# A change to a kernel

A Trainium2 kernel in raw Bass. Each change is traced through the code before it is run; then its result is given, and at the end why.

## The inputs

From the reference program:

~~~python
D_MODEL = 1024
BATCH = 1
SEQ = 256
DEPTH = 1
MIX_WIDTH = D_MODEL
MLA_WIDTH = MIX_WIDTH // 2
RET_WIDTH = MIX_WIDTH - MLA_WIDTH
MLA_HEADS = 4
MLA_NOPE_DIM = 128
MLA_ROPE_DIM = 64
MLA_QK_DIM = MLA_NOPE_DIM + MLA_ROPE_DIM
MLA_V_DIM = MLA_WIDTH // MLA_HEADS
MLA_Q_RANK = 256
MLA_KV_RANK = 128
Q_BLOCK = 128
RET_HEADS = 4
RET_HEAD_DIM = RET_WIDTH // RET_HEADS
RET_CHUNK = 128
MEM_TOKENS = 256
CROSS_HEADS = 4
CROSS_HEAD_DIM = D_MODEL // CROSS_HEADS
N_GROUPS = 4
EXPERTS_PER_GROUP = 8
N_EXPERTS = N_GROUPS * EXPERTS_PER_GROUP
TOP_K = 2
EXPERT_FF = 256
ROPE_BASE = 10000.0
EPS = 1e-6
NEG_INF = -1e30
IN_SPLITS = (MLA_Q_RANK, MLA_KV_RANK, MLA_ROPE_DIM, RET_WIDTH, RET_WIDTH, RET_WIDTH, RET_WIDTH)
IN_COLS = sum(IN_SPLITS)
D_RNN = D_MODEL
RG_HEADS = 4
RG_BLOCK = D_RNN // RG_HEADS
RG_C = 8.0
CONV4_WIDTH = 4
D_CONV = D_MODEL
CONV3_WIDTH = 3
D_FF = ((8 * D_MODEL + 3 * 256 - 1) // (3 * 256)) * 256
PLE_DIM = 256
W_IN = sum(IN_SPLITS_2)
def setup_inputs(seed=0):
    out = dict(first_inputs(seed))
    for name, value in second_inputs(seed + 1).items():
        if name != "x":
            out[name + "_2"] = value
    return out
def setup_inputs(seed=0):
    import zlib
    import numpy as np
    out = dict(_drawn_inputs(seed))
    spreads = {}
    factors = {'mla_q_norm_g': 7.698,
     'mla_kv_norm_g': 8.0,
     'mla_q_qk_g': 8.0,
     'mla_k_qk_g': 8.0,
     'ret_gn_g': 12.741,
     'cross_norm_g': 8.0,
     'mem_norm_g': 4.609,
     'cross_q_qk_g': 4.7,
     'cross_k_qk_g': 5.085,
     'b_rg_r_2': 200.0,
     'b_rg_i_2': 200.0,
     'g_ple_2': 200.0,
     'moe_norm_g': 8.0,
     'router_b_group': 8.0,
     'router_b_expert': 8.0,
     'g_mix_2': 8.0,
     'conv4_b_2': 64.0,
     'w_rg_r_2': 64.0,
     'w_rg_i_2': 38.0,
     'lru_lambda_2': 50.064,
     'g_ffn_2': 47.667,
     'p_2': 8.0,
     'conv4_w_2': 8.0,
     'w_ple_gate_2': 8.0,
     'w_ple_2': 8.0}
    for name, (base, spread) in spreads.items():
        noise = np.random.default_rng([zlib.crc32(name.encode()), seed]).standard_normal(out[name].shape)
        drawn = base * np.exp(spread * noise) if base else spread * noise
        out[name] = __import__('jax').numpy.asarray(drawn.astype(out[name].dtype))
    for name, factor in factors.items():
        out[name] = (out[name] * factor).astype(out[name].dtype)
    return out
~~~

## The kernel

This version passes the check below. Parts that the changes do not touch are left out, as marked.

~~~python
from contextlib import ExitStack
import numpy as np
import concourse.bass as bass
from concourse import mybir
F32 = mybir.dt.float32
F32R = mybir.dt.float32r
I32 = mybir.dt.int32
ALU = mybir.AluOpType
ACT = mybir.ActivationFunctionType
AX = mybir.AxisListType.X
P = 128
D = 1024
T = 2
KD = D // P
EPS = 1e-6
SLOT = 2048
RING = 3
HEADS = 4
NOPE, ROPE, QK = 128, 64, 192
CROSS = 256
GROUPS, PER_GROUP = 4, 8
EXPERTS = GROUPS * PER_GROUP
# ... lines 23 to 27 left out
VEC_ROWS = (4 + 3 + 4) * KD
def constants():
    ident = np.eye(P, dtype=np.float32)
# ... lines 31 to 46 left out
CONST_COLS = P + 2 * P + HEADS * 2 * P + 96 + PER_GROUP
def two_pi_parts():
    left, parts = 2 * np.pi, []
    for _ in range(3):
        unit = 2.0 ** (np.floor(np.log2(left)) - 7)
# ... lines 52 to 57 left out
def program(nc, a, out, ctx):
    def sb(name, shape, dt=F32):
        return ctx.enter_context(nc.sbuf_tensor(name, shape, dt))
    sems = {}
    def sem(name):
        if name not in sems:
            sems[name] = ctx.enter_context(nc.semaphore(name))
        return sems[name]
    bank = [ctx.enter_context(nc.psum_tensor(f"bank{b}", [P, 512], F32)) for b in range(8)]
# ... lines 67 to 70 left out
    xs = sb("xs", [P, T, D])
# ... lines 72 to 77 left out
    const = sb("const", [P, CONST_COLS])
    ident = const[:, 0:P]
# ... lines 80 to 83 left out
    norm_g = sb("norm_g", [P, 7, KD])
    MEM_G, ATTN_G, CROSS_G, MOE_G, MIX_G, FFN_G, PLE_G = range(7)
# ... lines 86 to 99 left out
    vec = sb("vec", [P, VEC_ROWS])
    conv4_w = vec[:, 0:4 * KD]
    conv3_w = vec[:, 4 * KD:7 * KD]
    conv4_b, half_br, half_bi, lam = (vec[:, (7 + n) * KD:(8 + n) * KD] for n in range(4))
    softplus2 = sb("softplus2", [P, KD])
    sums, inverse, rstd = (sb(n, [P, T]) for n in ("sums", "inverse", "rstd"))
# ... lines 106 to 113 left out
    exps = sb("exps", [P, T, GROUPS + PER_GROUP])
    route = sb("route", [P, 9, T * EXPERTS])
# ... lines 116 to 121 stand in the diff
    attention_memory = ExitStack()
    arena_words = 16896 + 384
# ... lines 124 to 131 left out
    v_cross = part(T * D).rearrange("p (t n) -> p t n", t=T)
    angle = v_cross.rearrange("p t n -> p (t n)")[:, 0:4 * T * 96].rearrange("p (s n) -> p s n", s=4)
    share1 = part(T * D)
    k_cross = share1.rearrange("p (t n) -> p t n", t=T)
# ... lines 136 to 169 left out
    mT_hi, mT_lo = rb("mT_hi", [P, KD, 2 * P], F32R), rb("mT_lo", [P, KD, 2 * P], F32R)
# ... lines 171 to 177 left out
    before = []
# ... lines 179 to 195 left out
    U_MOE = len(before)
    U_HEADS = U_MOE + 3 * EXPERTS
    UNITS_HEAD = 9
    U_OUT2 = U_HEADS + UNITS_HEAD * HEADS
# ... lines 200 to 213 left out
    def count(u0, per=0, i=0):
        return i * per + u0 if per else u0
    def slot_uses(u0, per=0, i=0):
        return i * (16 * per // RING) + 16 * (u0 // RING + 1) if per else 16 * (u0 // RING + 1)
    landed = [sem(f"weights_landed{s}") for s in range(RING)]
    hi_ready, lo_ready, unit_done = sem("w_hi_ready"), sem("w_lo_ready"), sem("unit_done")
    def load_unit(sp, src, cols, u0, per=0, i=0):
        if u0 >= RING:
            sp.wait_ge(hi_ready, count(u0 - RING + 1, per, i))
            sp.wait_ge(lo_ready, count(u0 - RING + 1, per, i))
        s = u0 % RING
        dst = stage[:, s, 0:cols]
        if len(src.shape) == 3:
            dst = dst.rearrange("p (k n) -> p k n", k=src.shape[1])
        sp.dma_start(dst, src).then_inc(landed[s], 16)
    def split_hi(act, cols, u0, per=0, i=0):
        s = u0 % RING
        act.wait_ge(landed[s], slot_uses(u0, per, i))
        if u0 >= RING:
            act.wait_ge(unit_done, count(u0 - RING + 1, per, i))
        nc.scalar.activation(w_hi[:, s, 0:cols], stage[:, s, 0:cols], ACT.Copy).then_inc(hi_ready, 1)
    def split_lo(dve, cols, u0, per=0, i=0):
        s = u0 % RING
# ... lines 237 to 243 stand in the diff
                + ["s0", "s1", "s2", "pT0", "pT1", "pT2", "o0", "o1"]
                + [f"cat{n}" for n in range(4)] + [f"crossq{n}" for n in range(4)]
                + [f"{w}{n}" for w in ("qc", "cs", "cp", "co") for n in range(4)]
                + [f"catc{n}" for n in range(4)] + [f"moe{n}" for n in range(4)] + ["router"]
                + [f"mix{n}" for n in range(4)] + [f"ffn{n}" for n in range(4)]
                + ["pT"] + [f"ple{n}" for n in range(4)])
    where = {name: (4 + n % 4, n // 4) for n, name in enumerate(products)}
    filled = [sem(f"bank{b}_filled") for b in range(4, 8)]
    freed = [sem(f"bank{b}_freed") for b in range(4, 8)]
    def to_fill(pe, name):
        b, g = where[name]
# ... lines 255 to 257 left out
    def fills(ins, name):
        ins.then_inc(filled[where[name][0] - 4], 1)
    def product(eng, name):
        b, g = where[name]
        eng.wait_ge(filled[b - 4], g + 1)
        return bank[b]
    def frees(ins, name):
        ins.then_inc(freed[where[name][0] - 4], 1)
    def been_read(eng, name):
        b, g = where[name]
# ... lines 268 to 276 stand in the diff
        (vec_in[7 * KD:8 * KD], a["conv4_b_2"][0].rearrange("(k p) -> k p", p=P)),
        (vec_in[8 * KD:9 * KD], a["b_rg_r_2"][0].rearrange("h (k p) -> (h k) p", p=P)),
# ... lines 279 to 288 left out
    for n, g in enumerate(("mla_q_qk_g", "mla_k_qk_g")):
        small_loads.append((nope_g[:, n:n + 1], a[g][0, 0:NOPE].rearrange("(p k) -> p k", k=1)))
        small_loads.append((rope_g[:, n], a[g][:, NOPE:QK].to_broadcast([P, ROPE])))
    for n, g in enumerate(("cross_q_qk_g", "cross_k_qk_g")):
        for k in range(2):
            small_loads.append((cqk_g[:, n, k:k + 1], a[g][0, P * k:P * k + P].rearrange("(p k) -> p k", k=1)))
    for t in range(T):
        small_loads.append((pos_i[:, t:t + 1], a["positions"][0, P * t:P * t + P].rearrange("(p k) -> p k", k=1)))
    chunk_freed = [sem("pair0_freed"), sem("pair1_freed")]
    (C_K, C_V, C_LAT, C_RQ, C_RK, C_RV, C_UQ, C_UKV, C_RG, C_OUT, C_CQ, C_CO, C_OUT2, C_PLE, C_GATE) = (
# ... lines 299 to 311 left out
    def routing(dve, then):
        tt, ts, stt = nc.vector.tensor_tensor, nc.vector.tensor_scalar, nc.vector.scalar_tensor_tensor
# ... lines 314 to 350 left out
        then(stt(bias, hot1, -3e38, bias, ALU.mult, ALU.add))
        first_of_largest(hot2, bias, best, PER_GROUP)
        then(tt(hot1, hot1, hot2, ALU.add))
# ... lines 354 to 369 left out
        then(ts(ee, ee, 0.5, None, ALU.mult))
        then(tt(gates[:].rearrange("p t (g e) -> p t g e", g=GROUPS), ee.unsqueeze(2).to_broadcast([P, T, GROUPS, PER_GROUP]),
                group_hot.unsqueeze(3).to_broadcast([P, T, GROUPS, PER_GROUP]), ALU.mult))
# ... lines 373 to 379 stand in the diff
        for u in range(2, U_MOE):
            load_unit(sp, *before[u], u)
        def swiglu_loads(gate_of, up_of, down_of, base, steps):
            load_unit(sp, gate_of(0), 2048, base)
            load_unit(sp, up_of(0), 2048, base + 1)
            with sp.Fori(0, steps - 1) as i:
                load_unit(sp, gate_of(i + 1), 2048, base + 2, 3, i)
                load_unit(sp, up_of(i + 1), 2048, base + 3, 3, i)
                load_unit(sp, down_of(i), 2048, base + 4, 3, i)
            load_unit(sp, down_of(steps - 1), 2048, base + 3 * steps - 1)
# ... lines 390 to 395 left out
        with sp.Fori(0, HEADS) as h:
            for j, group in enumerate((0, 1, 3, 4, 2)):
                load_unit(sp, w_in2[:, :, bass.ds(h * 256 + group * D, 256)], 2048, U_HEADS + j, UNITS_HEAD, h)
            for j in range(2):
                src = rg[j][bass.ds(h, 1)].rearrange("h p k n -> p (h k) n")
                load_unit(sp, src, 512, U_HEADS + 5 + j, UNITS_HEAD, h)
            for j, group in enumerate((5, 6)):
                load_unit(sp, w_in2[:, :, bass.ds(h * 256 + group * D, 256)], 2048, U_HEADS + 7 + j, UNITS_HEAD, h)
        for n, unit in enumerate(middle):
            load_unit(sp, *unit, U_OUT2 + n)
# ... lines 406 to 409 left out
        for n, unit in enumerate(last):
            load_unit(sp, *unit, U_PLE + n)
        for t in range(T):
            sp.wait_ge(sem("result"), t + 1)
            sp.dma_start(out[0].rearrange("(t p) d -> p t d", p=P)[:, t], xs[:, t]).then_inc(sem("stored"), 16)
# ... lines 415 to 426 stand in the diff
        def then(ins):
            chain[0] += 1
            ins.then_inc(sem("act_chain"), 1)
            act.wait_ge(sem("act_chain"), chain[0])
        split = [0]
        def splits_to(u):
# ... lines 433 to 448 stand in the diff
                if gain is None:
                    ins = nc.scalar.activation(xT_hi[:, 2 * n:2 * n + 2].rearrange("p k t -> p (k t)"), b[:, :], ACT.Copy)
                else:
                    for j in range(2):
                        k = 2 * n + j
# ... lines 454 to 463 stand in the diff
                ins = nc.scalar.activation(flat3(hidden[:])[:, 0:width], src_of(m), ACT.Square, accum_out=head_sums[:, m:m + 1])
                if m < n - 1:
                    then(ins)
            ins.then_inc(sem(name + "_sums"), 1)
        def copy_to(dst, name, rows=P, **kw):
            b = product(act, name)
            n = int(np.prod(dst.shape[1:]))
            src = b[0:rows, 0:n]
# ... lines 472 to 484 stand in the diff
        act.wait_ge(sem("angles_turned"), 1)
        nc.scalar.activation(trig[:, 0].rearrange("p t n -> p (t n)"), angle[:, 2], ACT.Sin).then_inc(sem("trig"), 1)
        been_read(act, "vec")
        then(nc.scalar.activation(lam_t[:, 0], lam, ACT.Abs))
        nc.scalar.activation(lam_t[:, 1], lam_t[:, 0], ACT.Exp, scale=-1.0).then_inc(sem("lambda_exp"), 1)
        nc.scalar.activation(r_hi[:], r_w[:], ACT.Copy).then_inc(sem("router_hi"), 1)
        for c in range(2):
            splits_to(2 * c + 4)
            act.wait_ge(unit_done, 2 * c + 2)
            for t in range(T):
                ins = nc.scalar.activation(k_cross[:, t, 512 * c:512 * c + 512], pair(C_K + c)[t][:, :], ACT.Copy)
# ... lines 496 to 498 left out
        head_squares(lambda m: k_cross[:, m // 4, 256 * (m % 4):256 * (m % 4) + 256], 8, 256, "kc")
        root(head_rstd[:, 0:8], head_inv[:, 0:8], "kc_inverse").then_inc(sem("kc_rstd"), 1)
        for c in range(2):
            splits_to(2 * c + 8)
            act.wait_ge(unit_done, 2 * c + 6)
            for t in range(T):
# ... lines 505 to 513 stand in the diff
            frees(ins, f"kc{n}")
        high_parts("attn", ATTN_G)
        splits_to(U_LAT + 4)
        act.wait_ge(unit_done, U_LAT + 2)
        for t in range(T):
            ins = nc.scalar.activation(latent[:, t], pair(C_LAT)[t][:, 0:448], ACT.Copy)
        ins.then_inc(chunk_freed[C_LAT % 2], 1)
        chunk_read(act, C_LAT)
        for m in range(4):
            src = latent[:, m % 2, 0:256] if m < 2 else latent[:, m % 2, 256:384]
            ins = nc.scalar.activation(hidden[:, 0, 0:src.shape[1]], src, ACT.Square, accum_out=lat_sums[:, m:m + 1])
# ... lines 525 to 527 left out
        root(lat_rstd[:], lat_inv[:], "lat_inverse").then_inc(sem("lat_rstd"), 1)
        def wide_copy(c, u, dst, name=None):
            act.wait_ge(unit_done, u + 1)
            for t in range(T):
                ins = nc.scalar.activation(dst[:, t], pair(c)[t][:, :], ACT.Copy)
            ins.then_inc(chunk_freed[c % 2], 1)
        splits_to(U_RK + 2)
# ... lines 535 to 566 left out
        root(head_rstd[:], head_inv[:], "qk_inverse").then_inc(sem("qk_rstd"), 1)
        root(gn_rstd[:], gn_inv[:], "gn_inverse").then_inc(sem("gn_rstd"), 1)
        splits_to(U_OUT + 2)
        act.wait_ge(unit_done, U_RG + 2)
        for t in range(T):
            nc.scalar.activation(r_gate[:, t], pair(C_RG)[t][:, :], ACT.Tanh, scale=0.5).then_inc(sem("rg_tanh"), 1)
        for w, dst, dst_r in ((0, qT_n, qT_r), (1, kT_n, kT_r)):
# ... lines 574 to 580 left out
        for m in range(8):
            part_ = scores[:, 128 * m:128 * m + 128] if m < 4 else scores[:, 512 + 256 * (m - 4):768 + 256 * (m - 4)]
            nc.scalar.activation(part_, part_, ACT.Exp, bias=neg_top[:, m:m + 1], scale=QK ** -0.5,
                                 accum_out=exp_sum[:, m:m + 1]).then_inc(sem("exped"), 1)
# ... lines 585 to 595 left out
        root(head_rstd[:, 0:8], head_inv[:, 0:8], "qc_inverse").then_inc(sem("qc_rstd"), 1)
# ... lines 597 to 618 left out
        def swiglu(name, base, steps):
            def tanhs(e):
                act.wait_ge(unit_done, up_done(base, e))
                for t in range(T):
                    nc.scalar.activation(silu_t[:, t], bank[4 + t][:, 0:FF], ACT.Tanh, scale=0.5).then_inc(sem(name + "_tanh"), 1)
            def high(e):
                act.wait_ge(sem(name + "_turned"), e + 1)
                nc.scalar.activation(aT_hi[:].rearrange("p k t -> p (k t)"), bank[6][:, :], ACT.Copy).then_inc(sem(name + "_aT_hi"), 1)
# ... lines 627 to 642 left out
        splits_to(U_HEADS + 2)
        norm(x, [("x_moe", 4)], "mix", MIX_G)
        with act.Fori(0, HEADS) as h:
            def unit(j):
                split_hi(act, 512 if j in (5, 6) else SLOT, U_HEADS + j, UNITS_HEAD, h)
            def done(j):
                act.wait_ge(unit_done, h * UNITS_HEAD + (U_HEADS + j + 1))
            def blocks(b):
                return b[:, :].rearrange("p (f t) -> p f t", f=2)
            unit(2)
            done(0)
            nc.scalar.activation(xpad[:, :, 3:259], blocks(bank[0]), ACT.Copy).then_inc(sem("rx_copied"), 1)
            unit(3)
            done(1)
            nc.scalar.activation(y_sq[:], bank[1][:, :], ACT.Square)
            nc.scalar.activation(y_in[:], bank[1][:, :], ACT.Copy).then_inc(sem("y_copied"), 1)
            act.wait_ge(sem("conv4_done"), h + 1)
            nc.scalar.activation(rx_hi[:], rx[:].rearrange("p f t -> p (f t)"), ACT.Copy).then_inc(sem("rx_hi"), 1)
            unit(4)
            done(2)
            nc.scalar.activation(c_in[:], bank[2][:, :], ACT.Copy).then_inc(sem("c_copied"), 1)
            act.wait_ge(sem("gelu_inner"), h + 1)
            nc.scalar.activation(y_tanh[:], y_sq[:], ACT.Tanh, scale=float(np.sqrt(2 / np.pi))).then_inc(sem("gelu_tanh"), 1)
# ... lines 666 to 672 stand in the diff
            act.wait_ge(sem("r_tanh"), h * 2 + 2)
# ... lines 674 to 687 stand in the diff
            done(8)
            nc.scalar.activation(gc_tanh[:], bank[6][:, :], ACT.Tanh, scale=0.5).then_inc(sem("gc_tanh"), 1)
            act.wait_ge(sem("merged"), h + 1)
            nc.scalar.activation(flat3(mT_hi[:])[:, bass.ds(h * 512, 512)], merged[:], ACT.Copy, scale=0.5).then_inc(sem("mT_hi"), 1)
        split[0] = U_OUT2 + 2
        splits_to(U_FFN + 2)
        norm(x, [("x_rnn", 2)], "ffn", FFN_G)
        swiglu("ffn", U_FFN, STEPS_FFN)
        split[0] = U_PLE
        splits_to(U_PLE + 2)
        copy_to(aT_hi[:], "pT").then_inc(sem("pT_hi"), 1)
        norm(x, [("x_ffn", 4)], "ple", PLE_G)
        act.wait_ge(unit_done, U_PLE + 1)
        for c in range(2):
            for t in range(T):
                ins = nc.scalar.activation(embed[:, t, 512 * c:512 * c + 512], pair(C_PLE + c)[t][:, :], ACT.Copy)
            ins.then_inc(chunk_freed[(C_PLE + c) % 2], 1)
        for c in range(2):
            splits_to(min(U_END, U_PLE + 2 * c + 5))
            act.wait_ge(unit_done, U_PLE + 2 * c + 3)
# ... lines 708 to 716 stand in the diff
        def then(ins):
            chain[0] += 1
            ins.then_inc(sem("dve_chain"), 1)
            dve.wait_ge(sem("dve_chain"), chain[0])
        split = [0]
        def splits_to(u):
            while split[0] < u:
                split_lo(dve, cols_of(split[0]), split[0])
                split[0] += 1
        tt, ts, stt = nc.vector.tensor_tensor, nc.vector.tensor_scalar, nc.vector.scalar_tensor_tensor
        def inverse_of(dst, src, width, ready, n, signal):
            dve.wait_ge(sem(ready), n)
            then(ts(dst, src, 1.0 / width, EPS, ALU.mult, ALU.add))
            nc.vector.reciprocal(dst, dst).then_inc(sem(signal), 1)
        def low_half(name, j, lo, hi, gain):
            b = bank[where[name][0]]
            return stt(lo, b[:, 256 * j:256 * j + 256], gain, hi.bitcast(F32), ALU.mult, ALU.subtract)
        def low_parts(name, gain):
            for n in range(4):
                dve.wait_ge(sem(name + "_hi"), n + 1)
                b = bank[where[f"{name}{n}"][0]]
                if gain is None:
                    ins = tt(flat3(xT_lo[:, 2 * n:2 * n + 2]), b[:, :], flat3(xT_hi[:, 2 * n:2 * n + 2]).bitcast(F32), ALU.subtract)
                else:
                    for j in range(2):
# ... lines 742 to 749 stand in the diff
            cos, sin = (trig[:, w, :, lo:hi].unsqueeze(2).to_broadcast([P, T, HEADS, n]) for w in (0, 1))
            x1, x2 = src[:, :, :, 0:n], src[:, :, :, n:2 * n]
# ... lines 752 to 755 left out
            tt(dst[:, :, :, 0:n], dst[:, :, :, 0:n], ta, ALU.subtract)
            return tt(dst[:, :, :, n:2 * n], dst[:, :, :, n:2 * n], tb, ALU.add)
# ... lines 758 to 764 stand in the diff
        for t in range(T):
            ins = ts(angle[:, 0, 96 * t:96 * t + 96], inv_freq, pos_f[:, t:t + 1], None, ALU.mult)
        then(ins)
        then(ts(angle[:, 3], angle[:, 0], float(np.float32(1 / (2 * np.pi))), MAGIC, ALU.mult, ALU.add))
        then(ts(angle[:, 3], angle[:, 3], MAGIC, None, ALU.subtract))
# ... lines 770 to 776 stand in the diff
        y, z, w, s = (lam_t[:, n] for n in (1, 2, 3, 4))
        then(ts(z, y, 2.0, None, ALU.add))
# ... lines 779 to 781 left out
        then(ts(s, w, 1.0 / 19, None, ALU.mult))
        for n in range(8, 0, -1):
            then(stt(s, s, 1.0 / (2 * n + 1), w, ALU.add, ALU.mult))
        then(stt(s, s, 1.0, z, ALU.add, ALU.mult))
        then(ts(softplus2[:], lam, -1.0, 0.0, ALU.mult, ALU.max))
        then(stt(softplus2[:], s, 2.0, softplus2[:], ALU.mult, ALU.add))
        then(ts(softplus2[:], softplus2[:], 2.0, None, ALU.mult))
        ts(half_br, half_br, 0.5, None, ALU.mult)
        then(ts(half_bi, half_bi, 0.5, None, ALU.mult))
        dve.wait_ge(sem("router_hi"), 1)
        tt(r_lo[:], r_w[:], r_hi[:].bitcast(F32), ALU.subtract).then_inc(sem("router_lo"), 1)
        splits_to(6)
        inverse_of(head_inv[:, 0:8], head_sums[:, 0:8], CROSS, "kc_sums", 1, "kc_inverse")
        dve.wait_ge(sem("kc_rstd"), 1)
        for m in range(8):
            part_ = k_cross[:, m // 4, 256 * (m % 4):256 * (m % 4) + 256]
# ... lines 798 to 804 stand in the diff
        then(ts(lat_inv[:, 2:4], lat_sums[:, 2:4], 1.0 / 128, EPS, ALU.mult, ALU.add))
        nc.vector.reciprocal(lat_inv[:], lat_inv[:]).then_inc(sem("lat_inverse"), 1)
        dve.wait_ge(sem("lat_rstd"), 1)
        for t in range(T):
            ts(latent[:, t, 0:256], latent[:, t, 0:256], lat_rstd[:, t:t + 1], None, ALU.mult)
            ins = ts(latent[:, t, 256:384], latent[:, t, 256:384], lat_rstd[:, 2 + t:3 + t], None, ALU.mult)
        ins.then_inc(sem("lat_scaled"), 1)
        splits_to(U_RK + 2)
# ... lines 813 to 822 left out
        splits_to(U_RV + 2)
# ... lines 824 to 826 left out
        splits_to(U_RG + 1)
# ... lines 828 to 853 left out
        for w, v in enumerate((q_mla, k_mla)):
            positions = v[:, :, :, NOPE:QK]
            gain = rope_g[:, w].unsqueeze(1).unsqueeze(1).to_broadcast([P, T, HEADS, ROPE])
# ... lines 857 to 869 left out
        for t in range(T):
            stt(xs[:, t, 512:1024], xs[:, t, 512:1024], 0.5, gn_g[:], ALU.mult, ALU.mult).then_inc(sem("gn_gained"), 1)
# ... lines 872 to 876 left out
        for t in range(T):
            tt(xs[:, t, 512:1024], xs[:, t, 512:1024], r_gate[:, t], ALU.mult).then_inc(sem("cat_scaled"), 1)
# ... lines 879 to 881 left out
        for n in (1, 2):
            b = product(dve, f"s{n}")
            frees(tt(scores[:, 512 * n:512 * n + 512].rearrange("p (h k) -> p h k", h=2), b[:, :].rearrange("p (h k) -> p h k", h=2),
                     mask.unsqueeze(1).to_broadcast([P, 2, 2 * P]), ALU.add), f"s{n}")
        for n in range(3):
            been_read(dve, f"s{n}")
        nc.vector.tensor_reduce(top[:, 0:4], scores[:, 0:512].rearrange("p (h k) -> p h k", h=4), AX, ALU.max)
        then(nc.vector.tensor_reduce(top[:, 4:8], scores[:, 512:1536].rearrange("p (h k) -> p h k", h=4), AX, ALU.max))
        ts(neg_top[:, 0:8], top[:, 0:8], -(QK ** -0.5), None, ALU.mult).then_inc(sem("masked"), 1)
        dve.wait_ge(sem("exped"), 8)
        then(nc.vector.reciprocal(exp_inv[:, 0:8], exp_sum[:, 0:8]))
        for t in range(T):
            b = product(dve, f"o{t}")
            ins = tt(xs[:, t, 0:512].rearrange("p (h d) -> p h d", h=HEADS), b[:, :].rearrange("p (h d) -> p h d", h=HEADS),
                     exp_inv[:, 4 * t:4 * t + 4].unsqueeze(2).to_broadcast([P, HEADS, P]), ALU.mult)
            frees(ins, f"o{t}")
        low_parts("cat", None)
        splits_to(U_CQ + 2)
        def add_chunks(chunk, u, signal):
            for c in range(2):
                dve.wait_ge(unit_done, u + 2 * c + 2)
                for t in range(T):
                    dst = x[:, t, 512 * c:512 * c + 512]
# ... lines 905 to 911 stand in the diff
        for m in range(8):
            part_ = q_cross[:, m // 4, 256 * (m % 4):256 * (m % 4) + 256]
            ins = ts(part_, part_, head_rstd[:, m:m + 1], None, ALU.mult)
        ins.then_inc(sem("qc_scaled"), 1)
        for n in range(4):
            b = product(dve, f"cs{n}")
            then(nc.vector.tensor_reduce(top[:, 2 * n:2 * n + 2], b[:, :].rearrange("p (h k) -> p h k", h=2), AX, ALU.max))
            ts(neg_top[:, 2 * n:2 * n + 2], top[:, 2 * n:2 * n + 2], -(CROSS ** -0.5), None, ALU.mult).then_inc(sem("cross_top"), 1)
        for n in range(4):
            been_read(dve, f"cs{n}")
        then(nc.vector.reciprocal(exp_inv[:, 0:8], exp_sum[:, 0:8]))
        for n in range(4):
            t, pair_of = n // 2, n % 2
            b = product(dve, f"co{n}")
            ins = tt(xs[:, t, 512 * pair_of:512 * pair_of + 512].rearrange("p (h d) -> p h d", h=2),
                     b[:, :].rearrange("p (h d) -> p h d", h=2),
                     exp_inv[:, 2 * n:2 * n + 2].unsqueeze(2).to_broadcast([P, 2, CROSS]), ALU.mult)
            frees(ins, f"co{n}")
# ... lines 930 to 936 stand in the diff
                for t in range(T):
                    dve.wait_ge(sem(name + "_tanh"), e * 2 + (t + 1))
                    stt(silu_g[:, t], silu_t[:, t], 1.0, bank[4 + t][:, 0:FF], ALU.add, ALU.mult).then_inc(sem(name + "_silu"), 1)
# ... lines 940 to 946 left out
            def step(i, first=False):
                if not first:
                    split_lo(dve, SLOT, base + 1, 3, i)
                split_lo(dve, SLOT, base + 2, 3, i)
                hiddens(i)
                split_lo(dve, SLOT, base + 3, 3, i)
# ... lines 953 to 956 left out
            split_lo(dve, SLOT, base + 1 + 3 * (steps - 1))
            hiddens(steps - 1)
            low(steps - 1)
            split_lo(dve, SLOT, base + 3 * steps - 1)
        def add_down(last_unit, signal):
            dve.wait_ge(unit_done, last_unit + 1)
            for n in range(4):
                dst = x[:, n % 2, 512 * (n // 2):512 * (n // 2) + 512]
                tt(dst, dst, bank[n][:, :], ALU.add).then_inc(sem(signal), 1)
        swiglu("moe", U_MOE, EXPERTS, lambda t, e: gates[:, t, bass.ds(e, 1)])
# ... lines 967 to 973 stand in the diff
        with dve.Fori(0, HEADS) as h:
            links = [0]
# ... lines 976 to 979 left out
            def unit(j):
                split_lo(dve, 512 if j in (5, 6) else SLOT, U_HEADS + j, UNITS_HEAD, h)
            def done(j):
                dve.wait_ge(unit_done, h * UNITS_HEAD + (U_HEADS + j + 1))
            def col(v, tap, f):
                return v[:, bass.ds(h * 2 + (tap * KD + f), 1)]
            unit(2)
            dve.wait_ge(sem("rx_copied"), h + 1)
            for f in range(2):
                ins = ts(rx[:, f], xpad[:, f, 0:256], col(conv4_w, 0, f), col(conv4_b, 0, f), ALU.mult, ALU.add)
            for tap in range(1, 4):
                link(ins)
                for f in range(2):
                    ins = stt(rx[:, f], xpad[:, f, tap:tap + 256], col(conv4_w, tap, f), rx[:, f], ALU.mult, ALU.add)
            ins.then_inc(sem("conv4_done"), 1)
            unit(3)
            dve.wait_ge(sem("y_copied"), h + 1)
            link(ts(y_sq[:], y_sq[:], 0.044715, 1.0, ALU.mult, ALU.add))
# ... lines 998 to 1000 left out
            unit(4)
            unit(5)
            dve.wait_ge(sem("gelu_tanh"), h + 1)
            link(stt(y_in[:], y_tanh[:], 1.0, y_in[:], ALU.add, ALU.mult))
            dve.wait_ge(sem("c_copied"), h + 1)
            done(3)
# ... lines 1007 to 1009 left out
            for f in range(2):
                ins = ts(conv3[:, f], cpad[:, f, 0:256], col(conv3_w, 0, f), None, ALU.mult)
            for tap in range(1, 3):
                link(ins)
                for f in range(2):
                    ins = stt(conv3[:, f], cpad[:, f, tap:tap + 256], col(conv3_w, tap, f), conv3[:, f], ALU.mult, ALU.add)
            link(ins)
            unit(6)
            done(4)
            y_conv = conv3[:].rearrange("p f t -> p (f t)")
# ... lines 1020 to 1025 stand in the diff
            link(nc.vector.reciprocal(q_inv[:], q_inv[:]))
            ts(decay_a[:], q_inv[:], 2.0, -1.0, ALU.mult, ALU.add)
            dve.wait_ge(sem("i_tanh"), h * 2 + 2)
            stt(u_in[:], i_tanh[:].rearrange("p f t -> p (f t)"), 1.0, rx[:].rearrange("p f t -> p (f t)"), ALU.add, ALU.mult)
# ... lines 1030 to 1032 left out
            for f in range(2):
                ins = nc.vector.tensor_tensor_scan(states[:, 256 * f:256 * f + 256], decay_a[:, 256 * f:256 * f + 256],
# ... lines 1035 to 1041 stand in the diff
            dve.wait_ge(sem("gc_tanh"), h + 1)
            link(stt(y_conv, gc_tanh[:], 1.0, y_conv, ALU.add, ALU.mult))
            stt(merged[:], y_in[:], 0.5, y_conv, ALU.mult, ALU.add).then_inc(sem("merged"), 1)
            dve.wait_ge(sem("mT_hi"), h + 1)
            stt(flat3(mT_lo[:])[:, bass.ds(h * 512, 512)], merged[:], 0.5,
                flat3(mT_hi[:])[:, bass.ds(h * 512, 512)].bitcast(F32), ALU.mult, ALU.subtract).then_inc(sem("mT_lo"), 1)
            assert links[0] == HEAD_LINKS, links[0]
# ... lines 1049 to 1055 stand in the diff
        splits_to(U_PLE + 2)
# ... lines 1057 to 1063 stand in the diff
            g, e = ple_gate[:, :, 512 * c:512 * c + 512], embed[:, :, 512 * c:512 * c + 512]
# ... lines 1065 to 1072 stand in the diff
    @block.tensor
    def _(pe):
# ... lines 1075 to 1079 left out
        def transpose(o, src):
            return nc.tensor.transpose(o, src, ident)
# ... lines 1082 to 1091 stand in the diff
                                w_hi[:, s, at:at + cols], w_lo[:, s, at:at + cols], start=kk == 0, stop=kk == KD - 1)
            ins.then_inc(unit_done, 1)
        def wide(c, u, cols=512, xt=None, th=xT_hi, tl=xT_lo, free=True):
# ... lines 1095 to 1104 stand in the diff
            view = xs[:].rearrange("p t (q k) -> p t k q", k=KD)
            for n in range(4):
                b = to_fill(pe, f"{name}{n}")
                for j in range(2):
                    for t in range(T):
                        ins = transpose(b[:, 256 * j + P * t:256 * j + P * t + P], view[:, t, 2 * n + j])
                fills(ins, f"{name}{n}")
        def turn_tiles(name, src_of, n=2):
            for i in range(n):
                b = to_fill(pe, f"{name}{i}")
                for j in range(2):
                    for t in range(T):
# ... lines 1117 to 1126 stand in the diff
        turn_tiles("kc", lambda j, t: k_cross[:, t, P * j:P * j + P], 4)
        turn_xs("attn", [("attn_scaled", T)])
        wide(C_LAT, U_LAT, 448, xt="attn")
        wide(C_RQ, U_RQ)
# ... lines 1131 to 1141 left out
        wide(C_RK, U_RK)
        wide(C_RV, U_RV)
        been_read(pe, "cq")
# ... lines 1145 to 1232 left out
        pe.wait_ge(sem("x_attn"), 2)
# ... lines 1234 to 1264 left out
        for n in range(4):
            been_read(pe, f"co{n}")
        turn_xs("catc", [])
        for c in range(2):
            chunk_read(pe, C_CQ + c)
        for c in range(2):
            wide(C_CO + c, U_CO + 2 * c, xt="catc", free=False)
        turn_xs("moe", [("moe_scaled", T)])
        for n in range(4):
            been_read(pe, f"moe{n}")
# ... lines 1275 to 1283 left out
        fills(ins, "router")
        been_read(pe, "router")
        pe.wait_ge(sem("x_cross"), 2)
        def swiglu(name, base, steps):
            def columns_of(which, u0, per, i):
# ... lines 1289 to 1294 stand in the diff
                ins.then_inc(unit_done, 1)
            def down(e, u0, per, i, first=False, last_step=False):
                pe.wait_ge(lo_ready, count(u0 + 1, per, i))
                pe.wait_ge(sem(name + "_aT_lo"), e + 1)
                s = u0 % RING
                for k in range(2):
                    for t in range(T):
                        for c in range(2):
                            at = D * k + 512 * c
# ... lines 1304 to 1314 left out
            columns_of(0, base, 0, 0)
            columns_of(1, base + 1, 0, 0)
# ... lines 1317 to 1331 left out
        pe.wait_ge(sem("x_moe"), 4)
        with pe.Fori(0, HEADS) as h:
            def features(j, b):
                pe.wait_ge(lo_ready, h * UNITS_HEAD + (U_HEADS + j + 1))
# ... lines 1336 to 1344 left out
            def block_diagonal(j, b):
                pe.wait_ge(lo_ready, h * UNITS_HEAD + (U_HEADS + j + 1))
                s = (U_HEADS + j) % RING
# ... lines 1348 to 1358 left out
            block_diagonal(5, 7)
            pe.wait_ge(sem("rx_copied"), h + 1)
# ... lines 1361 to 1372 stand in the diff
        b = to_fill(pe, "pT")
        view = p_in[:].rearrange("p t (q k) -> p t k q", k=2)
# ... lines 1375 to 1378 left out
        been_read(pe, "pT")
        pe.wait_ge(sem("x_ffn"), 4)
        pe.wait_ge(lo_ready, U_PLE + 1)
        s = U_PLE % RING
        for c in range(2):
            for k in range(2):
                for t in range(T):
                    at = D * k + 512 * c
# ... lines 1387 to 1389 left out
        turn_xs("ple", [("ple_scaled", T)])
        for c in range(2):
            chunk_read(pe, C_PLE + c)
        for c in range(2):
            wide(C_GATE + c, U_PLE + 1 + 2 * c, xt="ple", free=False)
_INS = ("x mem positions attn_norm_g w_in mla_q_norm_g mla_w_uq mla_kv_norm_g mla_w_ukv mla_q_qk_g mla_k_qk_g "
# ... lines 1396 to 1416 left out
~~~

## The check

Each version is built for the chip and then run in the instruction-level simulator with its race detector on. The run must end, and the outputs must be finite and agree with the reference within bounds. A version can fail by a data race, a semaphore race, a deadlock, NaN or inf, wrong values, a read of memory that it has not written, or a refusal by the build. The simulator fills memory that was never written with NaN and refuses most reads of bytes that still belong to an earlier tile. The race detector takes semaphore waits and drains, with what follows from them, as order. Queue order serves between TensorE's matmuls and transposes, except in the row-tile case below; on another engine it does not order a compute instruction's write after an earlier compute instruction's read, whatever the distance. It also counts as data races, when nothing orders them, two engines on one PSUM bank and 32-partition quadrant, reads included; two matmuls from different row tiles of one tiling mode into one bank and quadrant; and two Pool instructions in which different Q7 cores both read or both write the same 16 partitions, the cores being counted from each operand's start partition. A wait on an engine's compute instruction covers its earlier compute instructions. Most reads of SBUF or PSUM bytes last written under another tensor's name are refused, padding included.

## Change 1, to the kernel above

~~~diff
--- before.py
+++ after.py
@@ -116,6 +116,7 @@
     lam_t = sb("lam_t", [P, 6, KD])
     gates = sb("gates", [P, T, EXPERTS])
     half = sb("half", [P, 1])
+    eps_col, warm = sb("eps_col", [P, 1]), sb("warm", [P, 1])
     hidden = sb("hidden", [P, T, FF])
     silu_t = sb("silu_t", [P, T, FF])
     silu_g = sb("silu_g", [P, T, FF])
@@ -237,7 +238,7 @@
         dve.wait_ge(hi_ready, count(u0 + 1, per, i))
         nc.vector.tensor_tensor(w_lo[:, s, 0:cols], stage[:, s, 0:cols], w_hi[:, s, 0:cols].bitcast(F32),
                                 ALU.subtract).then_inc(lo_ready, 1)
-    products = (["vec"] + [f"mem{n}" for n in range(4)] + [f"kc{n}" for n in range(4)]
+    products = ([f"mem{n}" for n in range(4)] + ["vec"] + [f"kc{n}" for n in range(4)]
                 + [f"attn{n}" for n in range(4)]
                 + ["cq", "ckv", "rq0", "rq1", "rk0", "rk1", "rs0", "rs1", "rs2", "ro0", "ro1"]
                 + [f"{w}{n}" for w in ("qn", "qr", "kn", "kr") for n in (0, 1)]
@@ -268,9 +269,12 @@
         eng.wait_ge(freed[b - 4], g + 1)
     def row(v):
         return v.rearrange("(o n) -> o n", o=1)
-    small_loads = [(const[:], a["const"])]
+    first_loads = [(ident, a["const"][:, 0:P]),
+                   (norm_g[:, MEM_G], a["mem_norm_g"][0].rearrange("(p k) -> p k", k=KD))]
+    small_loads = [(const[:, P:], a["const"][:, P:])]
     for n, g in enumerate(("mem_norm_g", "attn_norm_g", "cross_norm_g", "moe_norm_g", "g_mix_2", "g_ffn_2", "g_ple_2")):
-        small_loads.append((norm_g[:, n], a[g][0].rearrange("(p k) -> p k", k=KD)))
+        if n != MEM_G:
+            small_loads.append((norm_g[:, n], a[g][0].rearrange("(p k) -> p k", k=KD)))
     small_loads += [
         (vec_in[0:4 * KD], a["conv4_w_2"][0].rearrange("w (k p) -> (w k) p", p=P)),
         (vec_in[4 * KD:7 * KD], a["conv3_w_2"][0].rearrange("w (k p) -> (w k) p", p=P)),
@@ -373,7 +377,8 @@
     block = ctx.enter_context(nc.Block())
     @block.sync
     def _(sp):
-        sp.dma_start(xs[:], a["mem"][0].rearrange("(t p) d -> p t d", p=P)).then_inc(sem("mem_loaded"), 16)
+        for t in range(T):
+            sp.dma_start(xs[:, t], a["mem"][0, P * t:P * t + P]).then_inc(sem(f"mem_loaded{t}"), 16)
         load_unit(sp, *before[0], 0)
         load_unit(sp, *before[1], 1)
         sp.dma_start(x[:], a["x"][0].rearrange("(t p) d -> p t d", p=P)).then_inc(sem("x_loaded"), 16)
@@ -415,12 +420,15 @@
         sp.wait_ge(sem("stored"), 16 * T)
     @block.gpsimd
     def _(pool):
+        nc.gpsimd.memset(eps_col[:], 1.0)
         nc.gpsimd.memset(half[:], 0.5).then_inc(sem("half_set"), 1)
         pool.wait_ge(sem("x_rnn"), 2)
         pool.dma_start(fin_g[:], row(a["g_final_2"]).to_broadcast([P, D])).then_inc(sem("last_loaded"), 16)
         pool.dma_start(p_in[:], a["p_2"][0, 0].rearrange("(t p) n -> p t n", p=P)).then_inc(sem("last_loaded"), 16)
     @block.scalar
     def _(act):
+        for dst, src in first_loads:
+            act.dma_start(dst, src).then_inc(sem("first_loaded"), 16)
         for dst, src in small_loads:
             act.dma_start(dst, src).then_inc(sem("constants_loaded"), 16)
         chain = [0]
@@ -433,16 +441,20 @@
             while split[0] < u:
                 split_hi(act, cols_of(split[0]), split[0])
                 split[0] += 1
-        def square_sums(src, junk, name):
-            for t in range(T):
-                nc.scalar.activation(junk[:, t], src[:, t], ACT.Square, accum_out=sums[:, t:t + 1]).then_inc(sem(name + "_sums"), 1)
         def root(dst, src, inverse_ready, n=1):
             act.wait_ge(sem(inverse_ready), n)
             return nc.scalar.activation(dst, src, ACT.Sqrt)
-        def scaled(src, name):
-            then(root(rstd[:], inverse[:], name + "_inverse"))
-            for t in range(T):
-                nc.scalar.activation(xs[:, t], src[:, t], ACT.Copy, scale=rstd[:, t:t + 1]).then_inc(sem(name + "_scaled"), 1)
+        def warm_up(func):
+            then(nc.scalar.activation(warm[:], eps_col[:], func))
+        def scaled(src, junk, ready, name):
+            warm_up(ACT.Sqrt)
+            for s_, n in ready:
+                act.wait_ge(sem(s_), n)
+            nc.scalar.activation(junk[:, 0], src[:, 0], ACT.Square, accum_out=sums[:, 0:1]).then_inc(sem(name + "_sums"), 1)
+            root(rstd[:], inverse[:], name + "_inverse").then_inc(sem(name + "_rstd"), 1)
+            act.wait_ge(sem(name + "_rstd"), 1)
+            if name != "final":
+                nc.scalar.activation(xs[:, 0], src[:, 0], ACT.Copy, scale=rstd[:, 0:1]).then_inc(sem(name + "_scaled"), 1)
         def high_parts(name, gain):
             for n in range(4):
                 b = product(act, f"{name}{n}")
@@ -454,10 +466,7 @@
                         ins = nc.scalar.activation(xT_hi[:, k], b[:, 256 * j:256 * j + 256], ACT.Copy, scale=norm_g[:, gain, k:k + 1])
                 ins.then_inc(sem(name + "_hi"), 1)
         def norm(src, ready, name, gain):
-            for s, n in ready:
-                act.wait_ge(sem(s), n)
-            square_sums(src, xs, name)
-            scaled(src, name)
+            scaled(src, xs, ready, name)
             high_parts(name, gain)
         def head_squares(src_of, n, width, name):
             for m in range(n):
@@ -472,13 +481,14 @@
             if len(dst.shape) == 3:
                 src = src.rearrange("p (k n) -> p k n", k=dst.shape[1])
             return nc.scalar.activation(dst, src, ACT.Copy, **kw)
-        act.wait_ge(sem("mem_loaded"), 16)
-        square_sums(xs, k_cross, "mem")
-        scaled(xs, "mem")
+        act.wait_ge(sem("half_set"), 1)
+        scaled(xs, k_cross, [("mem_loaded0", 16)], "mem")
+        splits_to(1)
+        act.wait_ge(sem("first_loaded"), 16 * len(first_loads))
+        high_parts("mem", MEM_G)
         splits_to(2)
         act.wait_ge(sem("constants_loaded"), 16 * len(small_loads))
         frees(copy_to(vec[:], "vec"), "vec")
-        high_parts("mem", MEM_G)
         act.wait_ge(sem("angles"), 1)
         nc.scalar.activation(trig[:, 1].rearrange("p t n -> p (t n)"), angle[:, 0], ACT.Sin)
         nc.scalar.activation(angle[:, 1], angle[:, 0], ACT.Abs).then_inc(sem("angles_abs"), 1)
@@ -505,9 +515,7 @@
                 ins = nc.scalar.activation(v_cross[:, t, 512 * c:512 * c + 512], pair(C_V + c)[t][:, :], ACT.Copy)
             ins.then_inc(chunk_freed[(C_V + c) % 2], 1)
         splits_to(U_LAT + 2)
-        act.wait_ge(sem("x_loaded"), 16)
-        square_sums(x, xs, "attn")
-        scaled(x, "attn")
+        scaled(x, xs, [("x_loaded", 16)], "attn")
         for n in range(4):
             for j in range(2):
                 ins = copy_half(act, f"kc{n}", j, k_crossT[:, 2 * n + j], cqk_g[:, 1, j:j + 1])
@@ -666,7 +674,7 @@
             unit(5)
             unit(6)
             unit(7)
-            done(5)
+            unit(8)
             for f in range(2):
                 nc.scalar.activation(r_tanh[:, f], blocks(bank[7])[:, f], ACT.Tanh, scale=0.5,
                                      bias=half_br[:, bass.ds(h * 2 + f, 1)]).then_inc(sem("r_tanh"), 1)
@@ -674,14 +682,13 @@
             for f in range(2):
                 nc.scalar.activation(tau[:, f], r_tanh[:, f], ACT.Tanh, scale=softplus2[:, bass.ds(h * 2 + f, 1)],
                                      bias=softplus2[:, bass.ds(h * 2 + f, 1)]).then_inc(sem("tau"), 1)
-            unit(8)
             done(6)
             for f in range(2):
                 nc.scalar.activation(i_tanh[:, f], blocks(bank[0])[:, f], ACT.Tanh, scale=0.5,
                                      bias=half_bi[:, bass.ds(h * 2 + f, 1)]).then_inc(sem("i_tanh"), 1)
+            split_hi(act, SLOT, U_HEADS + 9, UNITS_HEAD, h)
             act.wait_ge(sem("tau"), h * 2 + 2)
             nc.scalar.activation(root_tau[:], tau[:], ACT.Sqrt).then_inc(sem("root_tau"), 1)
-            split_hi(act, SLOT, U_HEADS + 9, UNITS_HEAD, h)
             split_hi(act, SLOT, U_HEADS + 10, UNITS_HEAD, h)
             done(7)
             nc.scalar.activation(gr_tanh[:], bank[5][:, :], ACT.Tanh, scale=0.5).then_inc(sem("gr_tanh"), 1)
@@ -708,9 +715,7 @@
             for t in range(T):
                 ins = nc.scalar.activation(ple_gate[:, t, 512 * c:512 * c + 512], pair(C_GATE + c)[t][:, :], ACT.Tanh, scale=0.5)
             ins.then_inc(chunk_freed[(C_GATE + c) % 2], 1)
-        act.wait_ge(sem("x_ple"), 2)
-        square_sums(x, xs, "final")
-        root(rstd[:], inverse[:], "final_inverse").then_inc(sem("final_rstd"), 1)
+        scaled(x, xs, [("x_ple", 2)], "final")
     @block.vector
     def _(dve):
         chain = [0]
@@ -742,8 +747,16 @@
                         k = 2 * n + j
                         ins = low_half(f"{name}{n}", j, xT_lo[:, k], xT_hi[:, k], norm_g[:, gain, k:k + 1])
                 frees(ins, f"{name}{n}")
-        def norm(name, gain):
-            inverse_of(inverse[:], sums[:], D, name + "_sums", T, name + "_inverse")
+        def scaled(src, junk, ready, name):
+            for s_, n in ready:
+                dve.wait_ge(sem(s_), n)
+            then(nc.vector.tensor_tensor_reduce(junk[:, 1], src[:, 1], src[:, 1], 1.0, 0.0, ALU.mult, ALU.add, sums[:, 1:2]))
+            inverse_of(inverse[:], sums[:], D, name + "_sums", 1, name + "_inverse")
+            dve.wait_ge(sem(name + "_rstd"), 1)
+            if name != "final":
+                ts(xs[:, 1], src[:, 1], rstd[:, 1:2], None, ALU.mult).then_inc(sem(name + "_scaled"), 1)
+        def norm(ready, name, gain):
+            scaled(x, xs, ready, name)
             low_parts(name, gain)
         def rope(src, dst, lo, hi, ta, tb):
             n = hi - lo
@@ -758,7 +771,10 @@
         def heads4(v, d):
             return v.rearrange("p (t h d) -> p t h d", t=T, d=d)
         tmp_a, tmp_b = silu_t[:].rearrange("p t f -> p (t f)"), silu_g[:].rearrange("p t f -> p (t f)")
-        inverse_of(inverse[:], sums[:], D, "mem_sums", T, "mem_inverse")
+        scaled(xs, k_cross, [("mem_loaded1", 16)], "mem")
+        splits_to(1)
+        dve.wait_ge(sem("first_loaded"), 16 * len(first_loads))
+        low_parts("mem", MEM_G)
         splits_to(2)
         dve.wait_ge(sem("constants_loaded"), 16 * len(small_loads))
         then(nc.vector.tensor_copy(pos_f[:], pos_i[:]))
@@ -770,7 +786,6 @@
         for piece in two_pi_parts():
             then(stt(angle[:, 0], angle[:, 3], -piece, angle[:, 0], ALU.mult, ALU.add))
         ts(angle[:, 0], angle[:, 0], PI_BELOW, -PI_BELOW, ALU.min, ALU.max).then_inc(sem("angles"), 1)
-        low_parts("mem", MEM_G)
         dve.wait_ge(sem("angles_abs"), 1)
         ts(angle[:, 2], angle[:, 1], -1.0, float(np.float32(np.pi / 2)), ALU.mult, ALU.add).then_inc(sem("angles_turned"), 1)
         dve.wait_ge(sem("lambda_exp"), 1)
@@ -798,7 +813,7 @@
             ins = ts(part_, part_, head_rstd[:, m:m + 1], None, ALU.mult)
         ins.then_inc(sem("kc_scaled"), 1)
         splits_to(U_LAT + 2)
-        norm("attn", ATTN_G)
+        norm([("x_loaded", 16)], "attn", ATTN_G)
         splits_to(U_LAT + 4)
         dve.wait_ge(sem("lat_sums"), 1)
         ts(lat_inv[:, 0:2], lat_sums[:, 0:2], 1.0 / 256, EPS, ALU.mult, ALU.add)
@@ -905,7 +920,7 @@
                     ins = tt(dst, dst, pair(chunk + c)[t][:, :], ALU.add)
                 ins.then_inc(sem(signal), 1)
         add_chunks(C_OUT, U_OUT, "x_attn")
-        norm("crossq", CROSS_G)
+        norm([("x_attn", 2)], "crossq", CROSS_G)
         splits_to(U_CQ + 6)
         inverse_of(head_inv[:, 0:8], head_sums[:, 0:8], CROSS, "qc_sums", 1, "qc_inverse")
         dve.wait_ge(sem("qc_rstd"), 1)
@@ -930,7 +945,7 @@
         low_parts("catc", None)
         splits_to(U_MOE + 2)
         add_chunks(C_CO, U_CO, "x_cross")
-        norm("moe", MOE_G)
+        norm([("x_cross", 2)], "moe", MOE_G)
         routing(dve, then)
         def swiglu(name, base, steps, gate_of):
             def hiddens(e):
@@ -967,7 +982,7 @@
         split[0] = U_HEADS
         splits_to(U_HEADS + 2)
         add_down(U_HEADS - 1, "x_moe")
-        norm("mix", MIX_G)
+        norm([("x_moe", 4)], "mix", MIX_G)
         nc.vector.memset(xpad[:, :, 0:3], 0.0)
         nc.vector.memset(cpad[:, :, 0:2], 0.0).then_inc(sem("padded"), 1)
         dve.wait_ge(sem("padded"), 1)
@@ -1020,6 +1035,7 @@
             tt(y_conv, bank[4][:, :], y_conv, ALU.mult).then_inc(sem("b_read"), 1)
             unit(7)
             unit(8)
+            split_lo(dve, SLOT, U_HEADS + 9, UNITS_HEAD, h)
             dve.wait_ge(sem("tau"), h * 2 + 2)
             tf = tau[:].rearrange("p f t -> p (f t)")
             link(ts(q_inv[:], tf, 1.0, None, ALU.add))
@@ -1035,7 +1051,6 @@
                                                    u_in[:, 256 * f:256 * f + 256], 0.0, ALU.mult, ALU.add)
             link(ins)
             link(tt(y_in[:], y_in[:], states[:], ALU.mult))
-            split_lo(dve, SLOT, U_HEADS + 9, UNITS_HEAD, h)
             split_lo(dve, SLOT, U_HEADS + 10, UNITS_HEAD, h)
             dve.wait_ge(sem("gr_tanh"), h + 1)
             stt(y_in[:], gr_tanh[:], 1.0, y_in[:], ALU.add, ALU.mult)
@@ -1049,7 +1064,7 @@
         split[0] = U_OUT2 + 2
         splits_to(U_FFN + 2)
         add_chunks(C_OUT2, U_OUT2, "x_rnn")
-        norm("ffn", FFN_G)
+        norm([("x_rnn", 2)], "ffn", FFN_G)
         dve.wait_ge(sem("half_set"), 1)
         swiglu("ffn", U_FFN, STEPS_FFN, lambda t, e: half[:, 0:1])
         split[0] = U_PLE
@@ -1057,7 +1072,7 @@
         dve.wait_ge(sem("pT_hi"), 1)
         frees(tt(flat3(aT_lo[:]), bank[where["pT"][0]][:, :], flat3(aT_hi[:]).bitcast(F32), ALU.subtract), "pT")
         add_down(U_PLE - 1, "x_ffn")
-        norm("ple", PLE_G)
+        norm([("x_ffn", 4)], "ple", PLE_G)
         for c in range(2):
             splits_to(min(U_END, U_PLE + 2 * c + 5))
             chunk_read(dve, C_GATE + c)
@@ -1065,8 +1080,7 @@
             then(stt(g, g, 1.0, e, ALU.add, ALU.mult))
             dst = x[:, :, 512 * c:512 * c + 512]
             stt(dst, g, 0.5, dst, ALU.mult, ALU.add).then_inc(sem("x_ple"), 1)
-        inverse_of(inverse[:], sums[:], D, "final_sums", T, "final_inverse")
-        dve.wait_ge(sem("final_rstd"), 1)
+        scaled(x, xs, [("x_ple", 2)], "final")
         dve.wait_ge(sem("last_loaded"), 32)
         for t in range(T):
             stt(xs[:, t], x[:, t], rstd[:, t:t + 1], fin_g[:], ALU.mult, ALU.mult).then_inc(sem("result"), 1)
@@ -1082,10 +1096,12 @@
         def chunk_free(c):
             if c >= 2:
                 chunk_read(pe, c - 2)
-        def wide_unit(u, c, h, cols, th, tl):
+        def wide_unit(u, c, h, cols, th, tl, xt=None):
             s = u % RING
             pe.wait_ge(lo_ready, u + 1)
             for k in range(4):
+                if xt is not None and k % 2 == 0:
+                    been_read(pe, f"{xt}{2 * h + k // 2}")
                 for t in range(T):
                     kk, at = 4 * h + k, cols * k
                     ins = three(pair(c)[t][:, 0:cols], th[:, kk, P * t:P * t + P], tl[:, kk, P * t:P * t + P],
@@ -1095,10 +1111,7 @@
             if free:
                 chunk_free(c)
             for h in range(2):
-                if xt is not None:
-                    for n in (2 * h, 2 * h + 1):
-                        been_read(pe, f"{xt}{n}")
-                wide_unit(u + h, c, h, cols, th, tl)
+                wide_unit(u + h, c, h, cols, th, tl, xt)
         def turn_xs(name, waits):
             for s, n in waits:
                 pe.wait_ge(sem(s), n)
@@ -1117,10 +1130,11 @@
                         src = src_of(2 * i + j, t)
                         ins = transpose(b[0:src.shape[1], 256 * j + P * t:256 * j + P * t + P], src)
                 fills(ins, f"{name}{i}")
+        pe.wait_ge(sem("first_loaded"), 16 * len(first_loads))
+        turn_xs("mem", [("mem_scaled", T)])
         pe.wait_ge(sem("constants_loaded"), 16 * len(small_loads))
         b = to_fill(pe, "vec")
         fills(nc.tensor.transpose(b[:, 0:VEC_ROWS], vec_in[:], ident[0:VEC_ROWS, 0:VEC_ROWS]), "vec")
-        turn_xs("mem", [("mem_scaled", T)])
         for c in range(4):
             wide(C_K + c, 2 * c, xt="mem")
         pe.wait_ge(sem("kc_scaled"), 1)
@@ -1289,6 +1303,8 @@
                 pe.wait_ge(lo_ready, count(u0 + 1, per, i))
                 s = u0 % RING
                 for k in range(KD):
+                    if u0 == base and per == 0 and k % 2 == 0:
+                        been_read(pe, f"{name}{k // 2}")
                     for t in range(T):
                         ins = three(bank[4 + t][:, FF * which:FF * which + FF], xT_hi[:, k, P * t:P * t + P], xT_lo[:, k, P * t:P * t + P],
                                     w_hi[:, s, FF * k:FF * k + FF], w_lo[:, s, FF * k:FF * k + FF], start=k == 0, stop=k == KD - 1)
@@ -1361,12 +1377,11 @@
             block_diagonal(6, 0)
             features(7, 5)
             features(8, 6)
-        pe.wait_ge(sem("mT_lo"), HEADS)
-        for c in range(2):
-            wide(C_OUT2 + c, U_OUT2 + 2 * c, th=mT_hi, tl=mT_lo, free=False)
+        for c in range(2):
+            for half_ in range(2):
+                pe.wait_ge(sem("mT_lo"), 2 * half_ + 2)
+                wide_unit(U_OUT2 + 2 * c + half_, C_OUT2 + c, half_, 512, mT_hi, mT_lo)
         turn_xs("ffn", [("ffn_scaled", T)])
-        for n in range(4):
-            been_read(pe, f"ffn{n}")
         pe.wait_ge(sem("x_rnn"), 2)
         swiglu("ffn", U_FFN, STEPS_FFN)
         pe.wait_ge(sem("last_loaded"), 32)
~~~

### Trace

1. Hunks in order.
- New SBUF `eps_col`, `warm` [P,1].
- `products`: "vec" moves behind mem0..3.
- `first_loads` (ident, MEM_G gain) split from `small_loads`.
- mem loads as two DMAs, `mem_loaded0/1`.
- Pool memsets `eps_col`; ACT issues `first_loads`.
- ACT `scaled` takes row tile 0, plus `warm_up`; DVE `scaled` takes tile 1 by `tensor_tensor_reduce`; new `<name>_rstd` semaphores.
- ACT, DVE and PE startup reordered.
- Head loop: `unit(8)` replaces `done(5)`; the split of unit +9 moves earlier on ACT and DVE.
- `norm` gets a ready list on DVE.
- PE: `been_read` of xt moves inside `wide_unit`; `columns_of` gains `been_read`; the C_OUT2 waits become 2 and 4; the four ffn `been_read` waits go.

2. New columns. Pool runs `memset(eps_col[:], 1.0)`, then `memset(half[:], 0.5).then_inc(half_set)`. ACT waits `half_set` 1 before the first `warm_up`, and that wait covers the earlier memset. `warm` is rewritten each time, but each write sits inside `then(...)`, so the writes are ordered.

3. Split norm, mem. ACT: Square of xs[:,0] into sums[:,0:1], inc `mem_sums` (1). DVE: reduce into sums[:,1:2] under `then`; `inverse_of` waits `mem_sums` 1, so both columns are present. ACT root waits `mem_inverse`, writes both rstd columns, incs `mem_rstd`; both engines wait on it before scaling. `mem_scaled` gets one increment from each engine, and PE waits for 2, the full total, so neither can stand in for the other. The in-place overwrites of xs[:,t] follow their own reads, by `mem_rstd` on ACT and by the chain on DVE.

4. Can the next norm's DVE write of xs[:,1] meet PE's transposes? For attn, DVE has passed `mem_hi` 4, which follows ACT's `product` waits on all four fills. The visible later norms follow a `low_parts` of the preceding turn: cat, catc, moe, mix, ffn, ple. rstd and sums are protected too, since PE fills only after `_scaled` 2 and ACT's `high_parts` waits on those fills. The `tensor_tensor_reduce` argument order is something the Trainium skill does not state; its operands are equal-shape SBUF fp32 and pass without a visible objection.

5. Reordered products: mem0..3 take banks 4,5,6,7 at g=0; vec (n=4) takes bank 4 at g=1; kc0 stays n=5. PE fills mem first, then vec. freed[0] goes to 1 by DVE for mem0 and to 2 by ACT for vec, which can only follow the vec fill. Startup waits: ACT needs `mem_inverse` from DVE, DVE needs `mem_hi` from ACT, and PE needs `first_loaded` 32. ACT and DVE split unit 0 before the parts and unit 1 after. No cycle. ident is waited by PE, MEM_G by ACT and DVE, and the rest by `constants_loaded`.

6. Head loop. Does dropping `done(5)` expose bank 7? `unit(8)` calls `split_hi`, which waits `unit_done` at h*9+U_HEADS+6, equal to `done(5)`. Unit +9 on ACT waits h*9+U_HEADS+7, equal to `done(6)`, already passed. DVE's earlier `split_lo` of +9 needs only ACT's split, and ACT reaches that without any DVE work placed later. Not a deadlock.

7. C_OUT2 now starts after `mT_lo` 2. Half 0 uses kk 0..3, the columns of heads 0 and 1; half 1 waits 4. Are banks 0..3 free of head 3's readers? `wide_unit` waits lo_ready U_OUT2+1, which is DVE's split of +9 at h=3. That follows ACT's split, issued after `i_tanh` on bank 0 and after the bank 1 and 2 copies. DVE's `tt(y_conv, bank[4]...)` and what precedes it also come before that split. The moved split carries the order here. The reader of bank 3 sits in left-out lines, apparently after `done(3)`.

8. `wide_unit` xt waits: k=0 gives 2h and k=2 gives 2h+1; kk=4h+k lies in product kk//2, the same number. Outputs are in `pair(c)`, taken as banks 0..3, while the xt products are in 4..7. So delayed waits only guard xT operands, and those are matched.

9. `columns_of` uses the same pattern, but its output is `bank[4 + t]`. Are banks 4 and 5 free at k=0? At k=0 it waits only for `{name}0`. Counting products: mem 4, vec 1 (5), kc 4 (9), attn 4 (13), eleven names (24), qn..kr 8 (32), s0..o1 8 (40), cat 4 (44), crossq 4 (48), qc/cs/cp/co 16 (64), catc 4 (68), moe 4 (72), router (73), mix 4 (77). So ffn0=77 is bank 5, ffn1=78 bank 6, ffn2=79 bank 7, ffn3=80 bank 4.

10. For "moe", the loop `for n in range(4): been_read(pe, f"moe{n}")` stays, and router is also waited, so banks 4 and 5 are free. For "ffn" the corresponding loop is removed. PE then runs `turn_xs("ffn", ...)`, waits `x_rnn` 2 (already satisfied, since the ffn norm needed it), enters `columns_of(0, base, 0, 0)` and waits lo_ready U_FFN+1. DVE did `splits_to(U_FFN + 2)` before the norm, so that is satisfied too.

11. Next comes `been_read(pe, "ffn0")`, met when DVE's low half of ffn0 releases bank 5. Then k=0, t=0: `three(bank[4][:, 0:FF], ..., start=True)`. Bank 4 holds ffn3's transposes. ACT reads them in `high_parts` at n=3 and DVE in `low_parts` at n=3, after `ffn_hi` 4. Nothing PE has waited on includes either read: freed for ffn0 follows only `ffn_hi` 1. The wait on ffn3 comes at k=6, after the bank has been written for k=0..5. t=1 into bank 5 is safe.

12. The other engines cannot supply the missing order: the fill of ffn3 precedes PE's own write, and ACT's later reads of bank 4 need only that fill. The first half of the bank is overwritten as well, so xT values for k=6 may be wrong, but the unordered accesses are met at that write. PSUM rules make TensorE writing against ACT or DVE reading one bank and quadrant a collision (the Trainium skill, PSUM).

13. Remaining places: final uses `final_rstd` before DVE overwrites xs[:,0], covering ACT's junk write; ple's `wide` keeps its outputs away from banks 4..7. Neither adds a fault.

14. Weighing: the missing order exists on every schedule, on the first trip of the ffn swiglu, and no earlier hunk shows a failure. Wrong values could follow but rank behind the race. The forecast is a data race on PSUM bank 4 between PE's first ffn gate matmul and the ACT/DVE reads of ffn3.

Verdict before the run: it fails with a data race (chance of passing: 4 in 100).

### Result

The version failed with a data race.

~~~text
PsumBankConflict: PSUM bank conflict (core 0): Activation READ(bank4) and the earlier PE WRITE(bank4) both use PSUM bank 4, partitions 0-31, and nothing orders them: the earlier instruction is PE instruction #6682 and engine Activation is only synchronized with PE instructions through #6679.
Prior Instruction I-4591 :  PE Matmult out=[dt.float32@bank4_set:[[512, 128], [1, 256]]] in=[dt.float32r@w_hi_set:[[6144, 128], [1, 256]], dt.float32r@xT_lo_set:[[2048, 128], [1, 128]]] start_tensor_calc=False stop_tensor_calc=False tile_size=(128, 128) tile_position=(0, 0) 
Current Instruction I-1090 : ACT Activation wait:S[bank4_filled]>=21 out=[dt.float32r@xT_hi_set+1536:[[2048, 128], [1, 256]]] in=[dt.float32@bank4_set:[[512, 128], [1, 256]], 0, dt.float32@norm_g_set+46:[[56, 128], [1, 1]], 0] func=ActivationFunctionType.Copy 
~~~

## Trying a fix

Step 11 found this fault. Filled count 21 on bank 4 is `ffn3`; offsets 1536 and 46 are its k=6 copy. PE #6682 is an ffn gate matmul at k=0, t=0. A repair must order every read of `ffn3` before it; `moe` still has that wait.

~~~diff
--- before.py
+++ after.py
@@ -1383,4 +1383,5 @@
                 wide_unit(U_OUT2 + 2 * c + half_, C_OUT2 + c, half_, 512, mT_hi, mT_lo)
         turn_xs("ffn", [("ffn_scaled", T)])
+        been_read(pe, "ffn3")
         pe.wait_ge(sem("x_rnn"), 2)
         swiglu("ffn", U_FFN, STEPS_FFN)
~~~

DVE frees `ffn3` only after `ffn_hi` 4, so one wait on it covers the ACT and DVE reads of bank 4 before PE writes it, and `columns_of` keeps its own waits for bank 5. The release needs only fills already issued, so no cycle arises. The remaining risk is a fault the stop hid in the ffn steps, the ple turn or the split final norm; those follow patterns that already ran. Chance of passing: 90 in 100.

The patched version passed the check.

The run confirms that waiting for `ffn3` ends the conflict and that no later step fails in the simulator; the patched version was not run on a chip. The patch cures the fault. It gives up the per-product overlap for ffn: DVE frees the four products in order, so the waits inside `columns_of` are then already met. The other hunks passed together, and none was tested alone.

## Why change 1 failed

The deciding rule is in the check's text and on the Trainium skill's PSUM page: two engines on one PSUM bank and quadrant need an order. The deleted loop of `been_read` on the ffn products supplied it. By that page an overlap on a chip raises `PSUM_COLLISION` and returns wrong reads, and by the code an early write also destroys unread transposes; harm there is real where the accesses meet, or where the write comes before a read it should follow.

The trace in hindsight. Steps 9 to 11 decided it, and they hold: the count that puts ffn3 in bank 4, and the wait for it that comes only at k=6.

The result settles that ACT's read of ffn3 is unordered with PE's write. DVE's read has the same gap by the code, though the message names only ACT. The patched version settles for the simulator the doubt over the `tensor_tensor_reduce` arguments in step 4, and the earlier start on `mT_lo` in step 7. Step 7's "apparently after `done(3)`" and step 8's "taken as banks 0..3" rested on left-out lines.

To carry over. When waits for transposed PSUM products are moved from before a matmul loop into it, map every product to its bank and check that the loop writes no bank before a wait that covers every other engine's read of the product held there. Check this for the first write to each output bank.
